# A change to a kernel

A Trainium2 kernel in Tile for eight cores. Each change is traced through the code before it is run; then its result is given, and at the end why.

## The inputs

From the reference program:

~~~python
D_MODEL = 1024
BATCH = 1
SEQ = 1024
DEPTH = 1
D_MIX = D_MODEL
ML_HEADS = 4
ML_DH = 96
ML_W = ML_HEADS * ML_DH
ML_CHUNK = 64
ML_CONV = 4
SB_HEADS = 6
SB_DH = 64
SB_W = SB_HEADS * SB_DH
SB_BLOCK = 128
S5_GROUP_CH = 16
S5_W = D_MIX - ML_W - SB_W
S5_GROUPS = S5_W // S5_GROUP_CH
S5_STATE = 64
S5_DT_MIN = 1e-3
S5_DT_MAX = 1e-1
D_FF = 2816
FFN_CONV = 3
EPS = 1e-6
IN_WIDTHS = (2 * ML_W, ML_W, ML_W, 2 * ML_HEADS, SB_W, SB_W, SB_W, S5_W)
N_IN = 4 * ML_W + 2 * ML_HEADS + 3 * SB_W + S5_W
kernel_name = 'hymba_style_mlstm_stickbreak_s5_hybrid'
_first_inputs = setup_float32
_narrow_inputs = setup_float32
~~~

The reference program's inputs, by name, type and shape, before any split over the cores:

~~~text
x: bfloat16 [1, 1024, 1024]
norm_mix_g: bfloat16 [1, 1024]
w_in: bfloat16 [1, 1024, 2952]
ml_conv_w: bfloat16 [1, 4, 768]
ml_conv_b: bfloat16 [1, 768]
ml_gate_b: bfloat16 [1, 8]
ml_out_g: bfloat16 [1, 4, 96]
sb_q_g: bfloat16 [1, 64]
sb_k_g: bfloat16 [1, 64]
sb_out_g: bfloat16 [1, 6, 64]
s5_a_re: bfloat16 [1, 16, 64]
s5_a_im: bfloat16 [1, 16, 64]
s5_log_dt: bfloat16 [1, 16]
s5_b_re: bfloat16 [1, 16, 64, 16]
s5_b_im: bfloat16 [1, 16, 64, 16]
s5_c_re: bfloat16 [1, 16, 16, 64]
s5_c_im: bfloat16 [1, 16, 16, 64]
s5_d: bfloat16 [1, 16, 16]
s5_glu_w: bfloat16 [1, 256, 256]
s5_glu_b: bfloat16 [1, 256]
s5_out_g: bfloat16 [1, 256]
w_out: bfloat16 [1, 1024, 1024]
norm_ffn_g: bfloat16 [1, 1024]
ffn_w_up: bfloat16 [1, 1024, 5632]
ffn_conv_w: bfloat16 [1, 3, 2816]
ffn_w_down: bfloat16 [1, 2816, 1024]
~~~

## The kernel

This version passes the check below.

~~~python
import math
import concourse.bass as bass
from concourse import mybir
from contextlib import ExitStack
from concourse.masks import make_identity
F32 = mybir.dt.float32
BF = mybir.dt.bfloat16
AF = mybir.ActivationFunctionType
OP = mybir.AluOpType
AX = mybir.AxisListType
CORES = [list(range(8))]
EPS = 1e-6
def input_shard_spec():
    ax = ("core_a", "core_b", "hbm")
    return {k: (None, ax) for k in ("s5_a_re", "s5_a_im", "s5_log_dt", "s5_b_re", "s5_b_im", "s5_c_re", "s5_c_im", "s5_d")}
def kernel(tc, ins, outs):
    nc = tc.nc
    V, A, G, T, S = nc.vector, nc.scalar, nc.gpsimd, nc.tensor, nc.sync
    pid_s = S.partition_id()
    pid_a = A.partition_id()
    pid_a = A.partition_id()
    pid_v = V.partition_id()
    with (
        nc.allow_low_precision("bf16 operands"),
        nc.allow_non_contiguous_dma("weight slices"),
        tc.sbuf_pool(name="c", bufs=1) as C,
        tc.sbuf_pool(name="w", bufs=1) as W,
        tc.psum_pool(name="ps", bufs=1) as PS,
        ExitStack() as stL,
        ExitStack() as ES,
        ExitStack() as stE,
    ):
        E = stE.enter_context(tc.sbuf_pool(name="e", bufs=1))
        L = stL.enter_context(tc.sbuf_pool(name="l", bufs=1, side="right"))
        def big(shape, dt=F32):
            return PS.tile(shape, dt, tag="big", bufs=2, name="big")
        def sm(shape, dt=F32):
            return PS.tile(shape, dt, tag="sm", bufs=4, name="sm")
        x = ins["x"]
        w_in = ins["w_in"][0]
        stG = E.tile([8, 128], BF, name="stG")
        stA = E.tile([32, 128], BF, name="stA")
        stB = W.tile([128, 128], BF, name="stB")
        V.memset(stA[:], 0.0)
        V.memset(stB[:], 0.0)
        xts = [E.tile([128, 2, 1024], BF, name=f"xt{i}") for i in range(4)]
        wc = E.tile([128, 8, 296], BF, name="wc")
        wh = E.tile([128, 8, 224], BF, name="wh")
        ldt = C.tile([1, 2], BF, name="ldt")
        bnat = E.tile([128, 2, 16], BF, name="bnat")
        cnat = E.tile([32, 2, 64], BF, name="cnat")
        gqk = L.tile([128, 2, 64], BF, name="gqk")
        gb = L.tile([128, 8], BF, name="gb")
        glw = W.tile([128, 2, 256], BF, name="glw")
        glb = W.tile([1, 256], BF, name="glb")
        hm_s = pid_s // 2
        hm_a = pid_a // 2
        hs_s = pid_s % 6
        def wcol(off, n):
            return w_in[:, bass.ds(off, n) if not isinstance(off, int) else slice(off, off + n)].rearrange("(k p) n -> p k n", p=128)
        def rows(ap):
            return ap.rearrange("(r c) -> r c", c=128)
        def xsrc(i):
            return x[0, i * 256:(i + 1) * 256, :].rearrange("(t p) n -> p t n", p=128)
        wt_src = [(wc[:, :, 8 + i * 64:72 + i * 64], wcol(hs_s * 64 + (1544 + 384 * i), 64)) for i in range(3)]
        wt_src += [(wc[:, :, 200 + i * 48:248 + i * 48], wcol(pid_s * 48 + (768 + 384 * i), 48)) for i in range(2)]
        wt_src += [(wc[:, :, 0:8], wcol(1536, 8))]
        wh_src = [(wh[:, :, i * 96:96 + i * 96], wcol(hm_s * 96 + 384 * i, 96)) for i in range(2)]
        wh_src += [(wh[:, :, 192:224], wcol(pid_s * 32 + 2696, 32))]
        cwv = ins["ml_conv_w"][0].rearrange("k (a c) -> k a c", a=2)[:, :, bass.ds(hm_a * 96, 96)]
        cbv = ins["ml_conv_b"][:, :].rearrange("k (a c) -> k a c", a=2)[:, :, bass.ds(hm_a * 96, 96)]
        stC = E.tile([5, 2, 96], BF, name="stC")
        small = [(stA[1:2, :], ins["s5_a_re"][:, :, :].rearrange("a g p -> a (g p)")),
                 (stA[2:3, :], ins["s5_a_im"][:, :, :].rearrange("a g p -> a (g p)")),
                 (ldt[:], ins["s5_log_dt"][:, :]),
                 (stA[3:4, 0:32], ins["s5_d"][:, :, :].rearrange("a g p -> a (g p)")),
                 (stC[0:4], cwv), (stC[4:5], cbv)]
        for i, (bn, cn) in enumerate((("s5_b_re", "s5_c_re"), ("s5_b_im", "s5_c_im"))):
            small.append((bnat[:, i, :], ins[bn][0].rearrange("g p h -> (g p) h")))
            small.append((cnat[:, i, :], ins[cn][0].rearrange("g h p -> (g h) p")))
        late = [(gqk[:, 0, :], ins["sb_q_g"][0].partition_broadcast(128)),
                (gqk[:, 1, :], ins["sb_k_g"][0].partition_broadcast(128)),
                (gb[:], ins["ml_gate_b"][0].partition_broadcast(128)),
                (stB[0:8, :], rows(ins["norm_ffn_g"][0, :])),
                (stB[8:11, :], rows(ins["ml_out_g"][0].rearrange("h d -> (h d)"))),
                (stB[11:14, :], rows(ins["sb_out_g"][0].rearrange("h d -> (h d)"))),
                (stB[14:16, :], rows(ins["s5_out_g"][0])),
                (stB[16:82, :], ins["ffn_conv_w"][0].rearrange("k (f c) -> (k f) c", c=128)),
                (glw[:], ins["s5_glu_w"][0].rearrange("(k p) n -> p k n", p=128)),
                (glb[:], ins["s5_glu_b"][:, :])]
        sx = [tc.alloc_semaphore(f"sx{i}") for i in range(4)]
        sg, swt, swh, ssm, slt = [tc.alloc_semaphore(n) for n in ("sg", "swt", "swh", "ssm", "slt")]
        done = {(sx[i], 16): [xts[i]] for i in range(4)}
        done[(sg, 16)] = [stG]
        done[(swt, 16 * 6)] = [wc]
        done[(swh, 16 * 3)] = [wh]
        done[(ssm, 16 * len(small))] = [stA, stC, ldt, bnat, cnat]
        done[(slt, 16 * len(late))] = [gqk, gb, stB, glw, glb]
        with tc.tile_critical(done=done, name="loads"):
            A.dma_start(out=xts[0][:], in_=xsrc(0)).then_inc(sx[0], 16)
            A.dma_start(out=stG[:], in_=rows(ins["norm_mix_g"][0, :])).then_inc(sg, 16)
            for o, src in wt_src:
                S.dma_start(out=o, in_=src).then_inc(swt, 16)
            S.dma_start(out=xts[1][:], in_=xsrc(1)).then_inc(sx[1], 16)
            for o, src in small:
                A.dma_start(out=o, in_=src).then_inc(ssm, 16)
            for o, src in wh_src:
                S.dma_start(out=o, in_=src).then_inc(swh, 16)
            for i in (2, 3):
                S.dma_start(out=xts[i][:], in_=xsrc(i)).then_inc(sx[i], 16)
            for o, src in late:
                S.dma_start(out=o, in_=src).then_inc(slt, 16)
        idb = C.tile([128, 128], BF, name="idb")
        make_identity(nc, idb[:])
        idf = C.tile([128, 128], F32, name="idf")
        V.tensor_copy(idf[:], idb[:])
        nidf = C.tile([128, 128], F32, name="nidf")
        V.tensor_scalar(out=nidf[:], in0=idb[:], scalar1=-1.0, scalar2=None, op0=OP.mult)
        ones = C.tile([128, 128], F32, name="ones")
        V.memset(ones[:], 1.0)
        onesb = C.tile([1, 128], BF, name="onesb")
        V.memset(onesb[:], 1.0)
        nones = C.tile([128, 128], BF, name="nones")
        V.memset(nones[:], -1.0)
        mhalf = C.tile([128, 16], F32, name="mhalf")
        V.memset(mhalf[:], -0.5)
        kvi = E.tile([128, 145], mybir.dt.int32, name="kvi")
        G.iota(kvi[:, 0:9], pattern=[[1, 9]], base=0, channel_multiplier=0)
        G.iota(kvi[:, 9:17], pattern=[[-1, 8]], base=7, channel_multiplier=0)
        G.iota(kvi[:, 17:145], pattern=[[1, 128]], base=0, channel_multiplier=0)
        kv = E.tile([128, 145], F32, name="kv")
        V.tensor_copy(kv[:], kvi[:])
        gm = E.tile([128, 2], F32, name="gm")
        V.memset(gm[:], 0.0)
        V.memset(gm[0:64, 0:1], 1.0)
        V.memset(gm[64:128, 1:2], 1.0)
        tri = C.tile([128, 128], F32, name="tri")
        G.memset(tri[:], 1.0)
        G.affine_select(out=tri[:], in_=tri[:], compare_op=OP.is_ge, fill=0.0, base=0, pattern=[[1, 128]], channel_multiplier=-1)
        ntri = C.tile([128, 128], BF, name="ntri")
        G.memset(ntri[:], -1.0)
        G.affine_select(out=ntri[:], in_=ntri[:], compare_op=OP.is_gt, fill=0.0, base=0, pattern=[[-1, 128]], channel_multiplier=1)
        smask = C.tile([128, 128], BF, name="smask")
        G.memset(smask[:], 0.0)
        G.affine_select(out=smask[:], in_=smask[:], compare_op=OP.is_gt, fill=-30000.0, base=0, pattern=[[1, 128]], channel_multiplier=-1)
        cmask = C.tile([128, 128], BF, name="cmask")
        G.memset(cmask[:], 0.0)
        G.affine_select(out=cmask[:], in_=cmask[:], compare_op=OP.is_ge, fill=-30000.0, base=0, pattern=[[1, 128]], channel_multiplier=-1)
        def rstd(out, ss, n, scale, eps=EPS):
            tmp = C.tile([128, 16], F32, tag="rstdt", name="rstdt", bufs=4)
            G.tensor_scalar(out=tmp[:, :n], in0=ss, scalar1=scale, scalar2=eps, op0=OP.mult, op1=OP.add)
            G.tensor_tensor(out=out, in0=tmp[:, :n], in1=mhalf[:, :n], op=OP.pow)
        def params_g():
            pg = sm([128, 8], BF)
            T.transpose(pg[:], stG[:], idb[0:8, 0:8])
            V.tensor_copy(prmg[:], pg[:])
        def wscale(w):
            for k in range(8):
                V.tensor_scalar(out=w[:, k, :], in0=w[:, k, :], scalar1=prmg[:, k:k + 1], scalar2=None, op0=OP.mult)
        prmg = C.tile([128, 8], F32, name="prmg")
        prmc = C.tile([96, 2, 8], F32, name="prmc")
        prm = C.tile([128, 32], F32, name="prm")
        sp_ = E.tile([128, 24], F32, name="sp_")
        c_ = lambda i: sp_[:, i:i + 1]
        lre, ardt, ft, f8 = c_(0), c_(1), c_(2), c_(3)
        aim = prm[:, 2:3]
        mag = L.tile([128, 17], F32, name="mag")
        trg = L.tile([128, 2, 145], F32, name="trg")
        snt, cst = trg[:, 0, 17:145], trg[:, 1, 17:145]
        def params_s5():
            V.tensor_copy(stA[0:1, :].rearrange("p (g c) -> p g c", g=2), ldt[:].unsqueeze(2).to_broadcast([1, 2, 64]))
            pp = sm([128, 32], BF)
            T.transpose(pp[:], stA[:], idb[0:32, 0:32])
            V.tensor_copy(prm[:], pp[:])
            pc = sm([96, 2, 8], BF)
            for i in range(2):
                T.transpose(pc[:, i, 0:5], stC[:, i, :], idb[0:5, 0:5])
            V.tensor_copy(prmc[:, :, 0:5], pc[:, :, 0:5])
            dt_ = E.tile([128, 1], F32, name="dt_")
            A.activation(dt_[:], prm[:, 0:1], AF.Exp)
            V.tensor_scalar(out=lre, in0=prm[:, 1:2], scalar1=-1e-4, scalar2=None, op0=OP.min)
            V.tensor_tensor(out=ardt, in0=lre, in1=dt_[:], op=OP.mult)
            V.tensor_scalar(out=ft, in0=aim, scalar1=dt_[:, 0:1], scalar2=1.0 / (2 * math.pi), op0=OP.mult, op1=OP.mult)
            MAGIC = 12582912.0
            V.tensor_scalar(out=f8, in0=ft, scalar1=8.0, scalar2=None, op0=OP.mult)
            V.tensor_scalar(out=c_(4), in0=f8, scalar1=MAGIC, scalar2=MAGIC, op0=OP.add, op1=OP.subtract)
            V.tensor_tensor(out=f8, in0=f8, in1=c_(4), op=OP.subtract)
            ang = E.tile([128, 2, 145], F32, name="ang")
            V.tensor_scalar(out=ang[:, 0, 0:17], in0=kv[:, 0:17], scalar1=ft, scalar2=None, op0=OP.mult)
            V.tensor_scalar(out=ang[:, 0, 17:145], in0=kv[:, 17:145], scalar1=f8, scalar2=None, op0=OP.mult)
            V.tensor_scalar(out=ang[:, 1, :], in0=ang[:, 0, :], scalar1=0.25, scalar2=None, op0=OP.add)
            rnd = L.tile([128, 2, 145], F32, tag="sp1", name="rnd")
            V.tensor_scalar(out=rnd[:], in0=ang[:], scalar1=MAGIC, scalar2=MAGIC, op0=OP.add, op1=OP.subtract)
            V.tensor_tensor(out=ang[:], in0=ang[:], in1=rnd[:], op=OP.subtract)
            A.activation(mag[:], kv[:, 0:17], AF.Exp, scale=ardt)
            A.activation(trg[:], ang[:], AF.Sin, scale=6.283185)
        xT = E.tile([128, 8, 1024], BF, name="xT")
        ssx = E.tile([128, 8], F32, name="ssx")
        rx_ = E.tile([128, 8], F32, name="rx_")
        pe = L.tile([128, 8, 136], F32, tag="pe", name="pe")
        vt = L.tile([128, 8, 160], BF, name="vt")
        vv = L.tile([128, 8, 49], BF, name="vv")
        V.memset(vv[:, :, 48:49], 1.0)
        sv = vt[:, :, 0:64]
        qraw = E.tile([96, 1027], BF, name="qraw")
        kraw = E.tile([96, 1027], BF, name="kraw")
        V.memset(qraw[:, 0:3], 0.0)
        V.memset(kraw[:, 0:3], 0.0)
        ut = E.tile([32, 1024], BF, name="ut")
        dg = E.tile([96, 2, 4, 96], BF, name="dg")
        qT = L.tile([96, 1024], BF, name="qT")
        kT = L.tile([96, 1024], BF, name="kT")
        qss = L.tile([128, 16], F32, name="qss")
        qrs = L.tile([128, 16], F32, name="qrs")
        hl = L.tile([128, 2, 8, 2, 64], BF, tag="hl", name="hl")
        sqT = L.tile([128, 1024], BF, tag="sqT", name="sqT")
        skT = L.tile([128, 1024], BF, tag="skT", name="skT")
        gqb = L.tile([128, 64], F32, name="gqb")
        def ssq(t):
            jk = L.tile([128, 1024], BF, tag="sp0", name="jk")
            A.activation(jk[:], xts[t // 2][:, t % 2, :], AF.Square, accum_out=ssx[:, t:t + 1])
            rstd(rx_[:, t:t + 1], ssx[:, t:t + 1], 1, 1.0 / 1024)
        def trp(t):
            tp = sm([128, 8, 128], BF)
            for k in range(8):
                T.transpose(tp[:, k, :], xts[t // 2][:, t % 2, k * 128:(k + 1) * 128], idb[:])
            V.tensor_copy(xT[:, :, t * 128:(t + 1) * 128], tp[:])
        def tokproj(t):
            pt = sm([128, 296])
            for k in range(8):
                T.matmul(pt[:], lhsT=xT[:, k, t * 128:(t + 1) * 128], rhs=wc[:, k, 0:296], start=(k == 0), stop=(k == 7))
            V.tensor_scalar(out=pe[:, t, :], in0=pt[:, 0:136], scalar1=rx_[:, t:t + 1], scalar2=None, op0=OP.mult)
            A.activation(vt[:, t, 0:160], pt[:, 136:296], AF.Copy, scale=rx_[:, t:t + 1])
        rbcs = [None, None]
        pjs = [None, None]
        def rbm(h):
            rb = sm([128, 512])
            for t in range(4):
                T.matmul(rb[:, t * 128:(t + 1) * 128], lhsT=rx_[:, h * 4 + t:h * 4 + t + 1].to_broadcast([128, 128]), rhs=idf[:], start=True, stop=True)
            rbcs[h] = L.tile([128, 512], F32, tag="sp2", name="rbc")
            A.copy(rbcs[h][:], rb[:])
        def chA(h):
            hs = slice(h * 512, (h + 1) * 512)
            pj = pjs[h] = big([128, 2, 512])
            for k in range(8):
                T.matmul(pj[:, 0, :], lhsT=wh[:, k, 96:224], rhs=xT[:, k, hs], start=(k == 0), stop=(k == 7))
            for k in range(8):
                T.matmul(pj[0:96, 1, :], lhsT=wh[:, k, 0:96], rhs=xT[:, k, hs], start=(k == 0), stop=(k == 7))
        def chE(h):
            pj, rbc = pjs[h], rbcs[h]
            hs = slice(h * 512, (h + 1) * 512)
            V.tensor_tensor(out=ut[:, hs], in0=pj[96:128, 0, :], in1=rbc[96:128, :], op=OP.mult)
            V.tensor_tensor(out=kraw[:, 3 + h * 512:515 + h * 512], in0=pj[0:96, 0, :], in1=rbc[0:96, :], op=OP.mult)
            V.tensor_tensor(out=qraw[:, 3 + h * 512:515 + h * 512], in0=pj[0:96, 1, :], in1=rbc[0:96, :], op=OP.mult)
        def conv(h):
            hs = slice(h * 512, (h + 1) * 512)
            for i, (src, dst) in enumerate(((kraw, kT), (qraw, qT))):
                cp = sm([96, 512])
                for j in range(4):
                    T.matmul(cp[:], lhsT=dg[:, 1 - i, j, :], rhs=src[:, h * 512 + j:h * 512 + j + 512], start=(j == 0), stop=(j == 3))
                A.activation(dst[:, hs], cp[:], AF.Silu, bias=prmc[:, 1 - i, 4:5])
        qkv = pe[:, :, 8:136].rearrange("p t (a d) -> p t a d", a=2)
        qrv = qrs[:].rearrange("p (t a) -> p t a", a=2)
        def sbn(h):
            ts = slice(h * 4, h * 4 + 4)
            qsq = L.tile([128, 4, 128], F32, tag="sp1", name="qsq")
            A.activation(qsq[:], pe[:, ts, 8:136], AF.Square)
            V.tensor_reduce(out=qss[:, h * 8:h * 8 + 8], in_=qsq[:].rearrange("p t (a d) -> p (t a) d", a=2), axis=AX.X, op=OP.add)
            rstd(qrs[:, h * 8:h * 8 + 8], qss[:, h * 8:h * 8 + 8], 8, 1.0 / 64)
        def sbe1(h):
            ts = slice(h * 4, h * 4 + 4)
            qf = L.tile([128, 4, 64], F32, tag="sp3", name="qf")
            V.tensor_tensor(out=qf[:], in0=qkv[:, ts, 0, :], in1=qrv[:, ts, 0:1].to_broadcast([128, 4, 64]), op=OP.mult)
            V.tensor_tensor(out=hl[:, 1, ts, 0, :], in0=qkv[:, ts, 1, :], in1=qrv[:, ts, 1:2].to_broadcast([128, 4, 64]), op=OP.mult)
            G.tensor_copy(hl[:, 1, ts, 1, :], hl[:, 1, ts, 0, :])
            V.tensor_tensor(out=qf[:], in0=qf[:], in1=gqb[:].unsqueeze(1).to_broadcast([128, 4, 64]), op=OP.mult)
            V.tensor_copy(hl[:, 0, ts, 0, :], qf[:])
            V.tensor_tensor(out=hl[:, 0, ts, 1, :], in0=qf[:], in1=hl[:, 0, ts, 0, :], op=OP.subtract)
        def sbt(h):
            qtp = sm([128, 2, 4, 128], BF)
            for a in (1, 0):
                for t in range(4):
                    T.transpose(qtp[:, a, t, :], hl[:, a, h * 4 + t].rearrange("p a d -> p (a d)"), idb[:])
            hs = slice(h * 512, (h + 1) * 512)
            A.copy(skT[:, hs], qtp[:, 1].rearrange("p a b -> p (a b)"))
            V.tensor_copy(sqT[:, hs], qtp[:, 0].rearrange("p a b -> p (a b)"))
        pw = E.tile([128, 2, 17], F32, name="pw")
        pim, pre = pw[:, 0, :], pw[:, 1, :]
        bb = E.tile([128, 2, 32], F32, name="bb")
        bpad = E.tile([128, 2, 7, 32], BF, name="bpad")
        V.memset(bpad[:], 0.0)
        cb = E.tile([128, 2, 32], F32, name="cb")
        ee = E.tile([128, 2, 8, 32], BF, name="ee")
        cl = L.tile([128, 2, 16, 32], BF, name="cl")
        V.memset(cl[:, :, 0:7, :], 0.0)
        et = L.tile([128, 2, 2, 128], BF, name="et")
        mt = L.tile([128, 2, 256], BF, name="mt")
        dgd = L.tile([32, 32], BF, name="dgd")
        U = L.tile([128, 2, 128], BF, name="U")
        uv = ut[:].rearrange("p (n t) -> p t n", t=8)
        def s5a():
            V.tensor_tensor(out=pw[:], in0=mag[:].unsqueeze(1).to_broadcast([128, 2, 17]), in1=trg[:, :, 0:17], op=OP.mult)
            lbr1, lbi = c_(5), pim[:, 1:2]
            V.tensor_scalar(out=lbr1, in0=pre[:, 1:2], scalar1=-1.0, scalar2=None, op0=OP.add)
            t6, t7, t8, rden = c_(6), c_(7), c_(8), c_(9)
            V.tensor_tensor(out=t6, in0=lre, in1=lre, op=OP.mult)
            V.tensor_tensor(out=t7, in0=aim, in1=aim, op=OP.mult)
            V.tensor_tensor(out=t8, in0=t6, in1=t7, op=OP.add)
            V.reciprocal(rden, t8)
            cr, ci = c_(10), c_(11)
            V.tensor_tensor(out=c_(12), in0=lbr1, in1=lre, op=OP.mult)
            V.tensor_tensor(out=c_(13), in0=lbi, in1=aim, op=OP.mult)
            V.tensor_tensor(out=c_(14), in0=c_(12), in1=c_(13), op=OP.add)
            V.tensor_tensor(out=cr, in0=c_(14), in1=rden, op=OP.mult)
            V.tensor_tensor(out=c_(15), in0=lbi, in1=lre, op=OP.mult)
            V.tensor_tensor(out=c_(16), in0=lbr1, in1=aim, op=OP.mult)
            V.tensor_tensor(out=c_(17), in0=c_(15), in1=c_(16), op=OP.subtract)
            V.tensor_tensor(out=ci, in0=c_(17), in1=rden, op=OP.mult)
            bm = E.tile([128, 2, 2, 16], F32, name="bm")
            V.tensor_tensor(out=bm[:], in0=bnat[:].unsqueeze(2).to_broadcast([128, 2, 2, 16]),
                            in1=gm[:].unsqueeze(1).unsqueeze(3).to_broadcast([128, 2, 2, 16]), op=OP.mult)
            bmv = bm[:].rearrange("p i g h -> p i (g h)")
            tb = E.tile([128, 2, 32], F32, name="tb")
            V.tensor_scalar(out=tb[:], in0=bmv, scalar1=ci, scalar2=None, op0=OP.mult)
            V.scalar_tensor_tensor(out=bb[:, 0, :], in0=bmv[:, 0, :], scalar=cr, in1=tb[:, 1, :], op0=OP.mult, op1=OP.subtract)
            V.scalar_tensor_tensor(out=bb[:, 1, :], in0=bmv[:, 1, :], scalar=cr, in1=tb[:, 0, :], op0=OP.mult, op1=OP.add)
            V.tensor_copy(bpad[:, :, 3, :], bb[:])
        def s5c():
            cst2 = E.tile([32, 2, 2, 64], BF, name="cst2")
            V.tensor_copy(cst2[:], cnat[:].unsqueeze(2).to_broadcast([32, 2, 2, 64]))
            cps = sm([128, 2, 32], BF)
            for i in range(2):
                T.transpose(cps[:, i, :], cst2[:, i].rearrange("p a b -> p (a b)"), idb[0:32, 0:32])
            V.tensor_tensor(out=cb[:].rearrange("p i (g h) -> p i g h", g=2), in0=cps[:].rearrange("p i (g h) -> p i g h", g=2),
                            in1=gm[:].unsqueeze(1).unsqueeze(3).to_broadcast([128, 2, 2, 16]), op=OP.mult)
        def cmul(out_re, out_im, off, n, z, neg_im, eng):
            tm = [E.tile([128, 9, 32], F32, tag="cm", bufs=3, name="cm") for _ in range(4)]
            pr = pre[:, off:off + n].unsqueeze(2).to_broadcast([128, n, 32])
            pi = pim[:, off:off + n].unsqueeze(2).to_broadcast([128, n, 32])
            zr = z[:, 0, :].unsqueeze(1).to_broadcast([128, n, 32])
            zi = z[:, 1, :].unsqueeze(1).to_broadcast([128, n, 32])
            a, b, c, d = [t[:, :n, :] for t in tm]
            eng.tensor_tensor(out=a, in0=pr, in1=zr, op=OP.mult)
            eng.tensor_tensor(out=b, in0=pi, in1=zi, op=OP.mult)
            eng.tensor_tensor(out=out_re, in0=a, in1=b, op=OP.subtract)
            eng.tensor_tensor(out=c, in0=pr, in1=zi, op=OP.mult)
            eng.tensor_tensor(out=d, in0=pi, in1=zr, op=OP.mult)
            if neg_im:
                V.scalar_tensor_tensor(out=out_im, in0=c, scalar=-1.0, in1=d, op0=OP.mult, op1=OP.subtract)
            else:
                eng.tensor_tensor(out=out_im, in0=c, in1=d, op=OP.add)
        def s5e():
            etp = sm([128, 2, 2, 128], BF)
            for i in range(2):
                for h in range(2):
                    T.transpose(etp[:, i, h, :], ee[:, i, h * 4:h * 4 + 4, :].rearrange("p a b -> p (a b)"), idb[:])
            V.tensor_copy(et[:], etp[:])
        def s5m():
            for h in range(2):
                mp = sm([128, 256])
                n = 0
                for m in range(4):
                    tp = h * 4 + m
                    for i in range(2):
                        T.matmul(mp[:], lhsT=bpad[:, i, 3 - m:7 - m, :].rearrange("p a b -> p (a b)"),
                                 rhs=cl[:, i, 7 - tp:15 - tp, :].rearrange("p a b -> p (a b)"), start=(n == 0), stop=(n == 7))
                        n += 1
                A.copy(mt[:, h, :], mp[:])
        def ucopy():
            for t in range(8):
                o = U[32 * (t % 4):32 * (t % 4) + 32, t // 4, :]
                (V.tensor_copy if t % 2 else A.copy)(o, uv[:, t, :])
        utL = L.tile([32, 1024], BF, tag="utL", name="utL")
        og = L.tile([128, 8, 48], BF, name="og")
        hm_v = pid_v // 2
        gi = L.tile([128, 8], F32, name="gi")
        gf = L.tile([128, 8], F32, name="gf")
        gbs = L.tile([128, 2], F32, name="gbs")
        prmB = C.tile([128, 82], F32, name="prmB")
        MS = ES.enter_context(tc.manual_schedule(engines={mybir.EngineType.PE, mybir.EngineType.Activation, mybir.EngineType.DVE, mybir.EngineType.Pool, mybir.EngineType.SP}))
        xown = W.tile([128, 1024], BF, name="xown")
        S.dma_start(out=xown[:], in_=x[0, bass.ds(pid_s * 128, 128), :])
        wo = []
        for n in range(2):
            won = W.tile([128, 8, 512], BF, tag=f"wo{n}", name=f"wo{n}")
            S.dma_start(out=won[:], in_=ins["w_out"][0, :, n * 512:(n + 1) * 512].rearrange("(k p) n -> p k n", p=128))
            wo.append(won)
        wug = W.tile([128, 8, 2816], BF, name="wug")
        wup = ins["ffn_w_up"][0].rearrange("(k p) n -> p k n", p=128)
        for c in range(4):
            S.dma_start(out=wug[:, :, c * 704:(c + 1) * 704], in_=wup[:, :, c * 704:(c + 1) * 704])
        trp(0)
        trp(1)
        ssq(0)
        ssq(1)
        params_g()
        wscale(wc)
        tokproj(0)
        trp(2)
        ssq(2)
        ssq(3)
        tokproj(1)
        trp(3)
        wscale(wh)
        tokproj(2)
        rbm(0)
        chA(0)
        tokproj(3)
        sbn(0)
        ssq(4)
        params_s5()
        chE(0)
        trp(4)
        trp(5)
        ssq(5)
        V.tensor_scalar(out=gqb[:], in0=gqk[:, 0, :], scalar1=0.125, scalar2=None, op0=OP.mult)
        V.tensor_tensor(out=gqb[:], in0=gqb[:], in1=gqk[:, 1, :], op=OP.mult)
        sbe1(0)
        tokproj(4)
        ssq(6)
        for i in range(2):
            for j in range(4):
                V.tensor_scalar(out=dg[:, i, j, :], in0=idb[0:96, 0:96], scalar1=prmc[:, i, j:j + 1], scalar2=None, op0=OP.mult)
        trp(6)
        tokproj(5)
        ssq(7)
        sbt(0)
        s5a()
        trp(7)
        s5c()
        rbm(1)
        chA(1)
        conv(0)
        cmul(ee[:, 0], ee[:, 1], 9, 8, bb, False, G)
        tokproj(6)
        tokproj(7)
        sbn(1)
        chE(1)
        G.tensor_copy(utL[:], ut[:])
        G.tensor_copy(vv[:, :, 0:48], vt[:, :, 64:112])
        sbe1(1)
        cmul(cl[:, 0, 7:16, :], cl[:, 1, 7:16, :], 0, 9, cb, True, G)
        sbt(1)
        s5e()
        A.activation(og[:], vt[:, :, 112:160], AF.Tanh, scale=0.5)
        conv(1)
        ucopy()
        V.tensor_copy(gi[:].unsqueeze(2), pe[:, :, bass.ds(hm_v, 1)])
        V.tensor_copy(gf[:].unsqueeze(2), pe[:, :, bass.ds(hm_v + 4, 1)])
        V.tensor_copy(gbs[:, 0:1], gb[:, bass.ds(hm_v, 1)])
        V.tensor_scalar(out=gbs[:, 1:2], in0=gb[:, bass.ds(hm_v + 4, 1)], scalar1=-1.0, scalar2=None, op0=OP.mult)
        V.tensor_scalar(out=dgd[:], in0=idb[0:32, 0:32], scalar1=prm[0:32, 3:4], scalar2=None, op0=OP.mult)
        nlf = L.tile([128, 8], F32, name="nlf")
        A.activation(nlf[:], gf[:], AF.Softplus, scale=-1.0, bias=gbs[:, 1:2])
        sps, lss = [None] * 8, [None] * 8
        def sbz(j):
            n0 = 1024 - 128 * j
            zp = big([128, 1024]) if j < 4 else sm([128, 512])
            for c in range(0, n0, 512):
                e = min(c + 512, n0)
                T.matmul(zp[:, c:e], lhsT=skT[:, j * 128:(j + 1) * 128], rhs=sqT[:, j * 128 + c:j * 128 + e], start=True, stop=(c > 0))
            T.matmul(zp[:, 0:128], lhsT=idb[:], rhs=smask[:], start=False, stop=True)
            sp = L.tile([128, n0], F32, tag=f"sp{j}", name=f"sp{j}")
            A.activation(sp[:], zp[:, :n0], AF.Softplus)
            ls = L.tile([128, n0], BF, tag=f"ls{j}", name=f"ls{j}")
            sps[j], lss[j] = sp, ls
            return zp
        def sbl(j, zp):
            V.tensor_tensor(out=lss[j][:], in0=zp[:, :1024 - 128 * j], in1=sps[j][:], op=OP.subtract)
        bu = sm([128, 2, 128])
        for i in range(2):
            for h in range(2):
                T.matmul(bu[:, i, :], lhsT=et[:, i, h, :], rhs=U[:, h, :], start=(h == 0), stop=(h == 1))
        z7 = sbz(7)
        z6 = sbz(6)
        sr = L.tile([128, 6, 128], F32, tag="sr", name="sr")
        V.tensor_tensor(out=sr[:, 0:2, :], in0=bu[:], in1=cst.unsqueeze(1).to_broadcast([128, 2, 128]), op=OP.mult)
        V.tensor_tensor(out=sr[:, 2:4, :], in0=bu[:], in1=snt.unsqueeze(1).to_broadcast([128, 2, 128]), op=OP.mult)
        V.tensor_tensor(out=sr[:, 4, :], in0=sr[:, 0, :], in1=sr[:, 3, :], op=OP.add)
        V.tensor_tensor(out=sr[:, 5, :], in0=sr[:, 1, :], in1=sr[:, 2, :], op=OP.subtract)
        sbl(7, z7)
        sbl(6, z6)
        nle = L.tile([128, 9], F32, name="nle")
        V.memset(nle[:, 0:1], 0.0)
        V.tensor_tensor_scan(out=nle[:, 1:9], data0=ones[:, 0:8], data1=nlf[:], initial=0.0, op0=OP.mult, op1=OP.add)
        z5 = sbz(5)
        z4 = sbz(4)
        nbp = sm([128, 8])
        T.matmul(nbp[:], lhsT=tri[:], rhs=nlf[:], start=True, stop=False)
        T.matmul(nbp[:], lhsT=ones[:], rhs=nle[:, 0:8], start=False, stop=True)
        ws = L.tile([128, 2, 128], F32, name="ws")
        r8 = mag[:, 8:9].to_broadcast([128, 128])
        for i in range(2):
            V.tensor_tensor_scan(out=ws[:, i, :], data0=r8, data1=sr[:, 4 + i, :], initial=0.0, op0=OP.mult, op1=OP.add)
        sbl(5, z5)
        nb = L.tile([128, 8], F32, name="nb")
        V.tensor_copy(nb[:], nbp[:])
        at = L.tile([128, 8], F32, name="at")
        V.scalar_tensor_tensor(out=at[:], in0=gi[:], scalar=gbs[:, 0:1], in1=nb[:], op0=OP.add, op1=OP.add)
        z3 = sbz(3)
        atp = sm([8, 128])
        T.transpose(atp[:], at[:], idf[:])
        sq = sr
        V.tensor_tensor(out=sq[:, 0:2, :], in0=ws[:], in1=cst.unsqueeze(1).to_broadcast([128, 2, 128]), op=OP.mult)
        V.tensor_tensor(out=sq[:, 2:4, :], in0=ws[:], in1=snt.unsqueeze(1).to_broadcast([128, 2, 128]), op=OP.mult)
        loc = L.tile([8, 128], F32, name="loc")
        V.tensor_tensor_scan(out=loc[:], data0=ones[0:8, :], data1=atp[:], initial=0.0, op0=OP.mult, op1=OP.max)
        z2 = sbz(2)
        lst = sm([1, 8])
        T.transpose(lst[:], loc[:, 127:128], idf[0:8, 0:8])
        st = L.tile([128, 2, 128], BF, name="st")
        V.memset(st[:, :, 0:1], 0.0)
        V.tensor_tensor(out=st[:, 0, 1:128], in0=sq[:, 0, 0:127], in1=sq[:, 3, 0:127], op=OP.subtract)
        V.tensor_tensor(out=st[:, 1, 1:128], in0=sq[:, 1, 0:127], in1=sq[:, 2, 0:127], op=OP.add)
        sbl(4, z4)
        car = L.tile([1, 9], F32, name="car")
        V.memset(car[:, 0:1], 0.0)
        V.tensor_tensor_scan(out=car[:, 1:9], data0=ones[0:1, 0:8], data1=lst[:], initial=0.0, op0=OP.mult, op1=OP.max)
        s5m()
        crp = sm([128, 2, 16])
        T.matmul(crp[:, 0, 0:9], lhsT=ones[0:1, :], rhs=car[:], start=True, stop=True)
        T.transpose(crp[:, 1, 0:8], loc[:], idf[0:8, 0:8])
        sbl(3, z3)
        crb = L.tile([128, 9], F32, name="crb")
        V.tensor_copy(crb[:], crp[:, 0, 0:9])
        Mt = L.tile([128, 8], F32, name="Mt")
        V.tensor_tensor(out=Mt[:], in0=crp[:, 1, 0:8], in1=crb[:, 0:8], op=OP.max)
        ex = L.tile([128, 4, 8], F32, name="ex")
        V.tensor_tensor(out=ex[:, 0], in0=at[:], in1=crb[:, 1:9], op=OP.subtract)
        V.tensor_tensor(out=ex[:, 1], in0=crb[:, 0:8], in1=Mt[:], op=OP.subtract)
        V.tensor_tensor(out=ex[:, 2], in0=nb[:], in1=Mt[:], op=OP.subtract)
        V.tensor_tensor(out=ex[:, 3], in0=crb[:, 0:8], in1=crb[:, 1:9], op=OP.subtract)
        sbl(2, z2)
        z1 = sbz(1)
        ktp = sm([128, 8, 96], BF)
        for t in range(8):
            T.transpose(ktp[:, t, :], kT[:, t * 128:(t + 1) * 128], idb[0:96, 0:96])
        kTok = L.tile([128, 8, 96], BF, name="kTok")
        V.tensor_copy(kTok[:], ktp[:])
        z0 = sbz(0)
        sbl(1, z1)
        sbl(0, z0)
        dmp = [sm([128, 4, 128]) for _ in range(2)]
        for t in range(8):
            o = dmp[t // 4][:, t % 4, :]
            T.matmul(o, lhsT=Mt[:, t:t + 1].to_broadcast([128, 128]), rhs=nidf[:], start=True, stop=False)
            T.matmul(o, lhsT=idf[:], rhs=at[:, t:t + 1].to_broadcast([128, 128]), start=False, stop=False)
            T.matmul(o, lhsT=idb[:], rhs=cmask[:], start=False, stop=True)
        yp = big([32, 8, 128])
        uvL = utL[:].rearrange("p (n t) -> p t n", t=8)
        for t in range(8):
            ops = [(mt[:, 0, t * 32:t * 32 + 32], U[:, 0, :])]
            if t >= 4:
                ops.append((mt[:, 1, t * 32:t * 32 + 32], U[:, 1, :]))
            ops += [(dgd[:], uvL[:, t, :])]
            ops += [(cl[:, i, 8 + t, :], st[:, i, :]) for i in range(2)]
            for n, (l, r) in enumerate(ops):
                T.matmul(yp[:, t, :], lhsT=l, rhs=r, start=(n == 0), stop=(n == len(ops) - 1))
        yg = L.tile([32, 1024], BF, tag="utL", name="yg")
        A.activation(yg[:].rearrange("p (n t) -> p t n", t=8), yp[:], AF.Gelu_apprx_tanh)
        A.activation(ex[:], ex[:], AF.Exp)
        ddpj = L.tile([128, 2, 8, 128], BF, tag="hl", name="ddpj")
        dd, pj = ddpj[:, 0], ddpj[:, 1]
        for i in range(2):
            A.activation(dd[:, 4 * i:4 * i + 4], dmp[i][:], AF.Exp)
        ytp = sm([128, 8, 32], BF)
        for t in range(8):
            T.transpose(ytp[:, t, :], yg[:, t * 128:(t + 1) * 128], idb[0:32, 0:32])
        send5 = C.tile([128, 8, 32], BF, name="send5")
        V.tensor_copy(send5[:], ytp[:])
        rx5 = C.tile([128, 8, 32], BF, name="rx5")
        rxm = C.tile([128, 8, 50], BF, name="rxm")
        rxs = C.tile([128, 8, 64], BF, name="rxs")
        def a2a(dst, src):
            with tc.collective(replica_groups=CORES, shared_outs=[dst[:]], sems=1) as cc:
                (recv,) = cc.sems
                cc.remote_dma_broadcast_einops(dst[:], src[:], remote_sem=recv, rearrange="R p S f -> S p R f")
                cc.wait_inc(recv, 16, acquire=[dst[:]])
        a2a(rx5, send5)
        ajs = [None] * 8
        def ep_(j):
            n0 = 1024 - 128 * j
            ep = big([128, 1024])
            for c in range(0, n0, 512):
                e = min(c + 512, n0)
                T.matmul(ep[:, c:e], lhsT=idb[:], rhs=lss[j][:, c:e], start=True, stop=False)
                js = [i for i in range(j + 1, 8) if (i - j) * 128 < e]
                T.matmul(ep[:, c:e], lhsT=ntri[:], rhs=sps[j][:, c:e].bitcast(BF)[:, 1::2], start=False, stop=(not js))
                for i in js:
                    lo = max((i - j) * 128, c)
                    T.matmul(ep[:, lo:e], lhsT=nones[:], rhs=sps[i][:, lo - (i - j) * 128:e - (i - j) * 128].bitcast(BF)[:, 1::2], start=False, stop=(i == js[-1]))
            aj = L.tile([128, n0], BF, tag=f"ls{j}", name=f"aj{j}")
            A.activation(aj[:], ep[:, :n0], AF.Exp)
            ajs[j] = aj
        scp = big([128, 8, 128])
        for t in range(8):
            T.matmul(scp[:, t, :], lhsT=kT[:, t * 128:(t + 1) * 128], rhs=qT[:, t * 128:(t + 1) * 128], start=True, stop=True)
        ve = L.tile([128, 8, 49], BF, name="ve")
        V.tensor_tensor(out=ve[:], in0=vv[:], in1=ex[:, 0].unsqueeze(2).to_broadcast([128, 8, 49]), op=OP.mult)
        dC = sm([96, 8, 49])
        for t in range(7):
            T.matmul(dC[:, t, :], lhsT=kTok[:, t, :], rhs=ve[:, t, :], start=True, stop=True)
        V.tensor_tensor(out=pj, in0=scp[:], in1=dd, op=OP.mult)
        ep_(0)
        Cs = L.tile([96, 7, 49], F32, tag="sqT", name="Cs")
        V.tensor_copy(Cs[:, 0, :], dC[:, 0, :])
        for t in range(1, 7):
            V.scalar_tensor_tensor(out=Cs[:, t, :], in0=Cs[:, t - 1, :], scalar=ex[0:96, 3, t:t + 1], in1=dC[:, t, :], op0=OP.mult, op1=OP.add)
        Cb = L.tile([96, 7, 49], BF, name="Cb")
        V.tensor_copy(Cb[:], Cs[:])
        hpA = sm([128, 8, 64])
        for t in range(8):
            T.matmul(hpA[:, t, 0:49], lhsT=pj[:, t, :], rhs=vv[:, t, :], start=True, stop=True)
        ep_(1)
        hpB = sm([128, 8, 64])
        for t in range(1, 8):
            T.matmul(hpB[:, t, 0:49], lhsT=qT[:, t * 128:(t + 1) * 128], rhs=Cb[:, t - 1, :], start=True, stop=True)
        SC = 96.0 ** -0.5
        dn = L.tile([128, 8], F32, name="dn")
        hn = L.tile([128, 8, 49], F32, tag="skT", name="hn")
        V.memset(hn[:, 0, :], 0.0)
        V.tensor_tensor(out=hn[:, 1:8, :], in0=hpB[:, 1:8, 0:49], in1=ex[:, 1, 1:8].unsqueeze(2).to_broadcast([128, 7, 49]), op=OP.mult)
        V.tensor_tensor(out=hn[:], in0=hn[:], in1=hpA[:, :, 0:49], op=OP.add)
        ep_(2)
        A.activation(dn[:].unsqueeze(2), hn[:, :, 48:49], AF.Abs, scale=SC)
        V.tensor_tensor(out=dn[:], in0=dn[:], in1=ex[:, 2], op=OP.max)
        V.reciprocal(dn[:], dn[:])
        hhq = L.tile([128, 2, 8, 48], F32, tag="sr", name="hhq")
        hh, hq = hhq[:, 0], hhq[:, 1]
        V.scalar_tensor_tensor(out=hh, in0=hn[:, :, 0:48], scalar=SC, in1=dn[:].unsqueeze(2).to_broadcast([128, 8, 48]), op0=OP.mult, op1=OP.mult)
        G.tensor_tensor(out=hq, in0=hh, in1=hh, op=OP.mult)
        hss = L.tile([128, 8], F32, name="hss")
        sendm = C.tile([128, 8, 50], BF, name="sendm")
        V.scalar_tensor_tensor(out=sendm[:, :, 0:48], in0=og[:], scalar=1.0, in1=hh, op0=OP.add, op1=OP.mult)
        V.tensor_reduce(out=hss[:], in_=hq, axis=AX.X, op=OP.add)
        V.tensor_copy(sendm[:, :, 48:49], hss[:].unsqueeze(2))
        V.tensor_tensor(out=sendm[:, :, 49:50], in0=hss[:].unsqueeze(2), in1=sendm[:, :, 48:49], op=OP.subtract)
        a2a(rxm, sendm)
        def glu1():
            V.tensor_copy(y5[:].rearrange("p (r d) -> p r d", r=8), rx5[:])
            yt = sm([128, 2, 128], BF)
            for k in range(2):
                T.transpose(yt[:, k, :], y5[:, k * 128:(k + 1) * 128], idb[:])
            V.tensor_copy(yT[:], yt[:])
        def glu2():
            gp = sm([128, 256])
            T.matmul(gp[:], lhsT=onesb[:], rhs=glb[:], start=True, stop=False)
            for k in range(2):
                T.matmul(gp[:], lhsT=yT[:, k, :], rhs=glw[:, k, :], start=False, stop=(k == 1))
            A.activation(th[:], gp[:], AF.Tanh, scale=0.5)
            V.scalar_tensor_tensor(out=h5[:], in0=th[:], scalar=1.0, in1=y5[:], op0=OP.add, op1=OP.mult)
        def glu3():
            A.activation(j5[:], h5[:], AF.Square, accum_out=s5s[:])
            rstd(r5[:], s5s[:], 1, 0.25 / 256)
            V.tensor_scalar(out=mix[:, 384:640], in0=h5[:], scalar1=r5[:, 0:1], scalar2=0.5, op0=OP.mult, op1=OP.mult)
        y5 = C.tile([128, 256], BF, name="y5")
        yT = C.tile([128, 2, 128], BF, name="yT")
        th = C.tile([128, 256], F32, name="th")
        h5 = C.tile([128, 256], F32, name="h5")
        j5 = C.tile([128, 256], BF, name="j5")
        s5s = C.tile([128, 1], F32, name="s5s")
        r5 = C.tile([128, 1], F32, name="r5")
        mix = C.tile([128, 640], BF, name="mix")
        ep_(3)
        op_ = sm([128, 8, 64])
        def av(t):
            for j in range(t + 1):
                T.matmul(op_[:, t, :], lhsT=ajs[j][:, (t - j) * 128:(t - j + 1) * 128], rhs=sv[:, j, :], start=(j == 0), stop=(j == t))
        oss = L.tile([128, 8], F32, name="oss")
        ors = L.tile([128, 8], F32, name="ors")
        oq = L.tile([128, 8, 64], F32, tag="pe", name="oq")
        sends = C.tile([128, 8, 64], BF, name="sends")
        def onorm(a, b):
            A.activation(oq[:, a:b], op_[:, a:b], AF.Square)
            V.tensor_reduce(out=oss[:, a:b], in_=oq[:, a:b], axis=AX.X, op=OP.add)
            rstd(ors[:, a:b], oss[:, a:b], b - a, 1.0 / 64)
        def osend(a, b):
            V.tensor_tensor(out=sends[:, a:b], in0=op_[:, a:b], in1=ors[:, a:b].unsqueeze(2).to_broadcast([128, b - a, 64]), op=OP.mult)
        ep_(4)
        av(0)
        av(1)
        glu1()
        ep_(5)
        av(2)
        av(3)
        ep_(6)
        glu2()
        ep_(7)
        onorm(0, 4)
        av(4)
        av(5)
        av(6)
        av(7)
        osend(0, 4)
        onorm(4, 8)
        glu3()
        osend(4, 8)
        a2a(rxs, sends)
        mss = C.tile([128, 4], F32, name="mss")
        V.tensor_reduce(out=mss[:], in_=rxm[:, :, 48:50].rearrange("p (h a) c -> p h a c", a=2), axis=AX.XY, op=OP.add)
        mrs = C.tile([128, 4], F32, name="mrs")
        rstd(mrs[:], mss[:], 4, 4.0 / 96, 4 * EPS)
        for a in range(2):
            V.tensor_tensor(out=mix[:, 0:384].rearrange("p (h a d) -> p h a d", h=4, a=2)[:, :, a, :], in0=rxm[:, a::2, 0:48],
                            in1=mrs[:].unsqueeze(2).to_broadcast([128, 4, 48]), op=OP.mult)
        ppb = sm([128, 128], BF)
        T.transpose(ppb[:], stB[:], idb[:])
        V.tensor_copy(prmB[:], ppb[:, 0:82])
        mxa = sm([128, 5, 128], BF)
        for i, c in enumerate((0, 128, 256, 384, 512)):
            T.transpose(mxa[:, i, :], mix[:, c:c + 128], idb[:])
        mxTa = C.tile([128, 5, 128], BF, name="mxTa")
        V.tensor_tensor(out=mxTa[:, 0:3], in0=mxa[:, 0:3], in1=prmB[:, 8:11].unsqueeze(2).to_broadcast([128, 3, 128]), op=OP.mult)
        V.tensor_tensor(out=mxTa[:, 3:5], in0=mxa[:, 3:5], in1=prmB[:, 14:16].unsqueeze(2).to_broadcast([128, 2, 128]), op=OP.mult)
        xp = big([128, 1024])
        for n in range(2):
            for i, k in enumerate((0, 1, 2, 6, 7)):
                T.matmul(xp[:, n * 512:(n + 1) * 512], lhsT=mxTa[:, i, :], rhs=wo[n][:, k, :], start=(i == 0), stop=False)
        sbm = C.tile([128, 384], BF, name="sbm")
        V.tensor_copy(sbm[:].rearrange("p (r d) -> p r d", r=6), rxs[:, 0:6, :])
        mxb = sm([128, 3, 128], BF)
        for i in range(3):
            T.transpose(mxb[:, i, :], sbm[:, i * 128:(i + 1) * 128], idb[:])
        mxTb = C.tile([128, 3, 128], BF, name="mxTb")
        V.tensor_tensor(out=mxTb[:], in0=mxb[:], in1=prmB[:, 11:14].unsqueeze(2).to_broadcast([128, 3, 128]), op=OP.mult)
        for n in range(2):
            for i in range(3):
                T.matmul(xp[:, n * 512:(n + 1) * 512], lhsT=mxTb[:, i, :], rhs=wo[n][:, 3 + i, :], start=False, stop=(i == 2))
        stE.close()
        stL.close()
        D = stE.enter_context(tc.sbuf_pool(name="d", bufs=1, reuse_waits="tile"))
        L = stL.enter_context(tc.sbuf_pool(name="l2", bufs=1, side="right", reuse_waits="tile"))
        wuv = D.tile([128, 8, 2816], BF, name="wuv")
        V.memset(wuv[0:1, 0, 0:1], 0.0)
        for c in range(4):
            S.dma_start(out=wuv[:, :, c * 704:(c + 1) * 704], in_=wup[:, :, 2816 + c * 704:2816 + (c + 1) * 704])
        wd = L.tile([128, 22, 1024], BF, name="wd")
        wdn = ins["ffn_w_down"][0].rearrange("(f p) n -> p f n", p=128)
        for n in range(2):
            for c in range(0, 22, 11):
                S.dma_start(out=wd[:, c:c + 11, n * 512:(n + 1) * 512], in_=wdn[:, c:c + 11, n * 512:(n + 1) * 512])
        x2b = L.tile([128, 1024], BF, name="x2b")
        jk2 = L.tile([128, 1024], BF, name="jk2")
        s2 = C.tile([128, 2], F32, name="s2")
        h2T = L.tile([128, 8, 128], BF, name="h2T")
        for n in range(2):
            cs_ = slice(n * 512, (n + 1) * 512)
            V.tensor_tensor(out=x2b[:, cs_], in0=xp[:, cs_], in1=xown[:, cs_], op=OP.add)
            A.activation(jk2[:, cs_], x2b[:, cs_], AF.Square, accum_out=s2[:, n:n + 1])
            h2p = sm([128, 4, 128], BF)
            for k in range(4):
                T.transpose(h2p[:, k, :], x2b[:, n * 512 + k * 128:n * 512 + (k + 1) * 128], idb[:])
            V.tensor_tensor(out=h2T[:, n * 4:n * 4 + 4], in0=h2p[:], in1=prmB[:, n * 4:n * 4 + 4].unsqueeze(2).to_broadcast([128, 4, 128]), op=OP.mult)
        x2 = L.tile([128, 1024], F32, name="x2")
        V.tensor_tensor(out=s2[:, 0:1], in0=s2[:, 0:1], in1=s2[:, 1:2], op=OP.add)
        r2 = C.tile([128, 1], F32, name="r2")
        rstd(r2[:], s2[:, 0:1], 1, 1.0 / 1024)
        V.tensor_tensor(out=x2[:], in0=xp[:], in1=xown[:], op=OP.add)
        rbs = C.tile([128, 128], F32, name="rbs")
        gbuf = D.tile([128, 22, 130], BF, name="gbuf")
        groups = [(f, min(f + 4, 22)) for f in range(0, 22, 4)]
        def up(w, f0, f1):
            ps = sm([128, 4, 128])
            for f in range(f0, f1):
                for k in range(8):
                    T.matmul(ps[:, f - f0, :], lhsT=w[:, k, f * 128:(f + 1) * 128], rhs=h2T[:, k, :], start=(k == 0), stop=(k == 7))
            return ps
        cw = lambda k, f: prmB[:, 16 + k * 22 + f:17 + k * 22 + f]
        ca = D.tile([128, 22, 128], BF, name="ca")
        for f0, f1 in groups:
            ps = up(wug, f0, f1)
            if f0 == 0:
                rb2 = sm([128, 128])
                T.matmul(rb2[:], lhsT=r2[:].to_broadcast([128, 128]), rhs=idf[:], start=True, stop=True)
                A.copy(rbs[:], rb2[:])
            V.tensor_tensor(out=gbuf[:, f0:f1, 2:130], in0=ps[:, 0:f1 - f0, :], in1=rbs[:].unsqueeze(1).to_broadcast([128, f1 - f0, 128]), op=OP.mult)
            for f in range(f0, f1):
                t0 = C.tile([128, 126], F32, tag="cv", name="cv", bufs=4)
                A.activation(t0[:], gbuf[:, f, 4:130], AF.Copy, scale=cw(2, f))
                V.scalar_tensor_tensor(out=t0[:], in0=gbuf[:, f, 3:129], scalar=cw(1, f), in1=t0[:], op0=OP.mult, op1=OP.add)
                V.scalar_tensor_tensor(out=ca[:, f, 2:128], in0=gbuf[:, f, 2:128], scalar=cw(0, f), in1=t0[:], op0=OP.mult, op1=OP.add)
        hal = C.tile([128, 22, 2], BF, name="hal")
        G.tensor_copy(hal[:], gbuf[:, :, 128:130])
        halo = C.tile([128, 9, 44], BF, name="halo")
        G.memset(halo[:, 0, :], 0.0)
        with tc.collective(replica_groups=CORES, shared_outs=[halo[:, 1:9, :]], sems=1) as cc:
            (recv,) = cc.sems
            cc.remote_dma_broadcast_einops(halo[:, 1:9, :], hal[:].rearrange("p f t -> p (f t)"), remote_sem=recv, repeat="R p c -> S p R c")
            cc.wait_inc(recv, 16, acquire=[halo[:, 1:9, :]])
        V.tensor_copy(gbuf[:, :, 0:2], halo[:, bass.ds(pid_v, 1), :].rearrange("p o (f t) -> p (o f) t", t=2))
        wb = lambda k: prmB[:, 16 + k * 22:38 + k * 22].unsqueeze(2).to_broadcast([128, 22, 2])
        c0 = C.tile([128, 3, 22, 2], F32, name="c0")
        for k in range(3):
            V.tensor_tensor(out=c0[:, k], in0=gbuf[:, :, k:k + 2], in1=wb(k), op=OP.mult)
        V.tensor_tensor(out=c0[:, 0], in0=c0[:, 0], in1=c0[:, 1], op=OP.add)
        V.tensor_tensor(out=ca[:, :, 0:2], in0=c0[:, 0], in1=c0[:, 2], op=OP.add)
        for f0, f1 in groups:
            ps = up(wuv, f0, f1)
            A.activation(ca[:, f0:f1, :], ca[:, f0:f1, :], AF.Silu)
            V.tensor_tensor(out=ca[:, f0:f1, :], in0=ca[:, f0:f1, :], in1=ps[:, 0:f1 - f0, :], op=OP.mult)
        dp = big([128, 1024])
        yo = L.tile([128, 1024], BF, name="yo")
        for n in range(2):
            cs_ = slice(n * 512, (n + 1) * 512)
            for f in range(22):
                T.matmul(dp[:, cs_], lhsT=ca[:, f, :], rhs=wd[:, f, cs_], start=(f == 0), stop=(f == 21))
            V.scalar_tensor_tensor(out=yo[:, cs_], in0=dp[:, cs_], scalar=r2[:, 0:1], in1=x2[:, cs_], op0=OP.mult, op1=OP.add)
            ev = W.tile([128, 8, 512], BF, name=f"ev{n}", tag=f"wo{n}")
            with tc.collective(replica_groups=CORES, shared_outs=[ev[:]], sems=1) as cc:
                (recv,) = cc.sems
                cc.remote_dma_broadcast_einops(ev[:], yo[:, cs_], remote_sem=recv, repeat="R p f -> S p R f")
                cc.wait_inc(recv, 16, acquire=[ev[:]])
            S.dma_start(out=outs[0][0][:, cs_].rearrange("(r p) f -> p r f", p=128), in_=ev[:])
~~~

## The check

Each version is built for the chip and then run in the instruction-level simulator with its race detector on. The run must end, and the outputs must be finite and agree with the reference within bounds. A version can fail by a data race, a semaphore race, a deadlock, NaN or inf, wrong values, a read of memory that it has not written, or a refusal by the build. The simulator fills memory that was never written with NaN and refuses most reads of bytes that still belong to an earlier tile. Tile gives a tile its slot at its first write; tiles of one tag take their slots in the order in which the code first writes them, while other ready work may be reordered; a deadlock over slots is found when the kernel is built.

## Change 1, to the kernel above

~~~diff
--- before.py
+++ after.py
@@ -377,6 +377,12 @@
         gf = L.tile([128, 8], F32, name="gf")
         gbs = L.tile([128, 2], F32, name="gbs")
         prmB = C.tile([128, 82], F32, name="prmB")
+        wz = C.tile([128, 128], BF, name="wz")
+        V.memset(wz[:], 0.0)
+        def warm(n):
+            wp = sm([128, 4, 128])
+            for i in range(n):
+                T.matmul(wp[:], lhsT=wz[:, 0:128], rhs=wz[:].unsqueeze(1).to_broadcast([128, 4, 128]), start=True, stop=True)
         MS = ES.enter_context(tc.manual_schedule(engines={mybir.EngineType.PE, mybir.EngineType.Activation, mybir.EngineType.DVE, mybir.EngineType.Pool, mybir.EngineType.SP}))
         xown = W.tile([128, 1024], BF, name="xown")
         S.dma_start(out=xown[:], in_=x[0, bass.ds(pid_s * 128, 128), :])
@@ -389,56 +395,57 @@
         wup = ins["ffn_w_up"][0].rearrange("(k p) n -> p k n", p=128)
         for c in range(4):
             S.dma_start(out=wug[:, :, c * 704:(c + 1) * 704], in_=wup[:, :, c * 704:(c + 1) * 704])
+        warm(8)
         trp(0)
         trp(1)
         ssq(0)
+        params_g()
         ssq(1)
-        params_g()
         wscale(wc)
+        params_s5()
+        s5c()
         tokproj(0)
+        ssq(2)
         trp(2)
-        ssq(2)
         ssq(3)
         tokproj(1)
         trp(3)
         wscale(wh)
         tokproj(2)
+        ssq(4)
+        trp(4)
+        tokproj(3)
         rbm(0)
+        sbn(0)
         chA(0)
-        tokproj(3)
-        sbn(0)
-        ssq(4)
-        params_s5()
-        chE(0)
-        trp(4)
+        s5a()
+        cmul(ee[:, 0], ee[:, 1], 9, 8, bb, False, G)
         trp(5)
         ssq(5)
         V.tensor_scalar(out=gqb[:], in0=gqk[:, 0, :], scalar1=0.125, scalar2=None, op0=OP.mult)
         V.tensor_tensor(out=gqb[:], in0=gqb[:], in1=gqk[:, 1, :], op=OP.mult)
+        ssq(6)
+        tokproj(4)
         sbe1(0)
-        tokproj(4)
-        ssq(6)
+        chE(0)
+        trp(6)
+        ssq(7)
+        tokproj(5)
         for i in range(2):
             for j in range(4):
                 V.tensor_scalar(out=dg[:, i, j, :], in0=idb[0:96, 0:96], scalar1=prmc[:, i, j:j + 1], scalar2=None, op0=OP.mult)
-        trp(6)
-        tokproj(5)
-        ssq(7)
+        trp(7)
         sbt(0)
-        s5a()
-        trp(7)
-        s5c()
+        tokproj(6)
+        tokproj(7)
+        sbn(1)
         rbm(1)
         chA(1)
         conv(0)
-        cmul(ee[:, 0], ee[:, 1], 9, 8, bb, False, G)
-        tokproj(6)
-        tokproj(7)
-        sbn(1)
+        sbe1(1)
         chE(1)
         G.tensor_copy(utL[:], ut[:])
         G.tensor_copy(vv[:, :, 0:48], vt[:, :, 64:112])
-        sbe1(1)
         cmul(cl[:, 0, 7:16, :], cl[:, 1, 7:16, :], 0, 9, cb, True, G)
         sbt(1)
         s5e()
@@ -452,6 +459,11 @@
         V.tensor_scalar(out=dgd[:], in0=idb[0:32, 0:32], scalar1=prm[0:32, 3:4], scalar2=None, op0=OP.mult)
         nlf = L.tile([128, 8], F32, name="nlf")
         A.activation(nlf[:], gf[:], AF.Softplus, scale=-1.0, bias=gbs[:, 1:2])
+        stE.close()
+        D = stE.enter_context(tc.sbuf_pool(name="d", bufs=1, reuse_waits="tile"))
+        wuv = D.tile([128, 8, 2816], BF, name="wuv")
+        for c in range(4):
+            S.dma_start(out=wuv[:, :, c * 704:(c + 1) * 704], in_=wup[:, :, 2816 + c * 704:2816 + (c + 1) * 704])
         sps, lss = [None] * 8, [None] * 8
         def sbz(j):
             n0 = 1024 - 128 * j
@@ -726,15 +738,10 @@
         for n in range(2):
             for i in range(3):
                 T.matmul(xp[:, n * 512:(n + 1) * 512], lhsT=mxTb[:, i, :], rhs=wo[n][:, 3 + i, :], start=False, stop=(i == 2))
-        stE.close()
         stL.close()
-        D = stE.enter_context(tc.sbuf_pool(name="d", bufs=1, reuse_waits="tile"))
         L = stL.enter_context(tc.sbuf_pool(name="l2", bufs=1, side="right", reuse_waits="tile"))
-        wuv = D.tile([128, 8, 2816], BF, name="wuv")
-        V.memset(wuv[0:1, 0, 0:1], 0.0)
-        for c in range(4):
-            S.dma_start(out=wuv[:, :, c * 704:(c + 1) * 704], in_=wup[:, :, 2816 + c * 704:2816 + (c + 1) * 704])
         wd = L.tile([128, 22, 1024], BF, name="wd")
+        V.memset(wd[0:1, 0, 0:1], 0.0)
         wdn = ins["ffn_w_down"][0].rearrange("(f p) n -> p f n", p=128)
         for n in range(2):
             for c in range(0, 22, 11):
~~~

### Trace

1. Hunks in order.
 - New `wz` (C, 256 bytes per partition) and helper `warm`, which takes one `sm` slot.
 - `warm(8)` is called first. `params_s5`, `s5c`, `s5a` and the first `cmul` move earlier. `ssq`, `trp`, `tokproj`, `rbm`, `sbn`, `chA`, `chE` and `sbe1` are permuted, touching tags `sm`, `big`, `rstdt` and `sp0` to `sp3`.
 - `stE.close()`, pool `d`, `wuv` and its four DMAs move to just after `nlf`, ahead of `sbz`.
 - The `wuv` memset goes. A one-element memset of `wd` comes in, and only `stL.close()` stays at the old place.

2. `warm(8)`: `wp` is [128,4,128] fp32, 2048 bytes, one bank. Banks are 2×2 for `big` plus 4×1 for `sm`, which is 8. Both operands are bf16 in SBUF and `V.memset(wz[:], 0.0)` precedes them. All eight matmuls have `start=True` and write 512 columns. Nobody reads `wp`, so its slot waits only on the last matmul. This closes.

3. Do the early parameters have their inputs? `params_s5` reads `stA`, `ldt`, `stC`, `kv` and `idb`. The first three come under `done[(ssm, ...)]`, and the others are written before the schedule. `s5c` reads `cnat` and `gm`, also written. `s5a` reads `mag`, `trg` and `bnat`. `mag` and `trg` come from `params_s5`, now well before it. `cmul` into `ee` needs `pw` and `bb`, both written by `s5a`, directly above. No input is missing.

4. Slots, first trips: the `sm` order is wp, tp0, tp1, pg, then pp in wp's slot, pc after tp0, cps after tp1, and pt0 after pg. Each release is a V copy written before the new claimant. Tag `cm` has three buffers for four tiles: `d` takes a's slot after the subtract that reads `a`, and that subtract precedes the multiply writing `d`. No cycle appears.

5. Middle trip: `rbm(0)` reads `rx_` 0..3, set by `ssq(0..3)`. `chA(0)` follows `trp(3)` and `wscale(wh)`. `chE(0)` now follows `sbe1(0)`, still ahead of `rbm(1)`, which reuses `sp2`. `qsq` takes `sp1` after `rnd`, whose last read is in `params_s5`.
 Last trip: `trp(7)` and `ssq(7)` precede `rbm(1)` and `chA(1)`. `conv(0)` has `dg` and `chE(0)`. `sbe1(1)` follows `sbn(1)`. The utL copy still follows `chE(1)`. The permutation holds.

6. Does E have readers after the moved close? `xT`, `wc`, `wh`, `rx_`, `qraw`, `kraw` and `dg` end with `conv(1)`. `ut` ends with `ucopy` and the utL copy. `ee` ends with `s5e`, and `cb` with the second `cmul`. `cst`, `snt` and `mag` are in L, and `prm` is in C. What remains is `bpad = E.tile([128, 2, 7, 32], BF, name="bpad")`. Its reader `s5m()` stands after `car`, below the close: `T.matmul(mp[:], lhsT=bpad[:, i, 3 - m:7 - m, :]...`. So 16 matmuls read a tile whose pool is closed.

7. Do its bytes fall under `wuv`? `wuv` takes 8·2816·2 = 45056 bytes. Slots come at first write, and `V.memset(bpad[:], 0.0)` runs before the manual schedule, while `xT`, `ut` and `dg` are first written inside it. Ahead of `bpad` stand about 27 KiB of loads and constants plus 4108 bytes of `qraw` and `kraw`, so it would start near 31 KiB, inside `wuv`. If addresses follow the `tile()` calls instead, it starts near 52 KiB, beyond `wuv`. The printed lines do not fix the layout.

8. What orders DMA and read? `s5m` never reads `wuv`, so no data edge joins them. A release that covers readers traced later would make the DMA wait for `s5m`. A release made at close would not, and the matmuls would then read bytes handed to `wuv`.

9. Space: D needs 45056+5720+5632 = 56408 bytes, against about 59.5 KB for E, so the early pool does not outgrow E. The `wd` memset is one bf16 zero on V, covered by the later load of column 0. The lost `wuv` memset carried no data, since the four DMAs fill all 2816 columns.

10. The permutation, `warm` and the space hold. The one fault found is `bpad`, owned by the closed E and read by `s5m` after `wuv` has claimed that region. The forecast is a refused read of memory that no longer belongs to its tile. Some chance of passing remains if releases wait for later readers or the layout spares `bpad`.

Verdict before the run: it reads memory that it has not written, or goes out of bounds (chance of passing: 32 in 100).

### Result

The version passed the check.

## Why change 1 passed

A near version was refused by the build:

~~~text
ValueError: Not enough space for pool "l" with 64.375 kb per partition, max_allocated=0 in MemoryType.SB. There was 64.1875 kb per partition left
Pool allocated at kernel.py:34
~~~

From that version to this one:

~~~diff
--- before.py
+++ after.py
@@ -378,10 +378,10 @@
         gbs = L.tile([128, 2], F32, name="gbs")
         prmB = C.tile([128, 82], F32, name="prmB")
-        wz = C.tile([128, 512], BF, name="wz")
+        wz = C.tile([128, 128], BF, name="wz")
         V.memset(wz[:], 0.0)
         def warm(n):
-            wp = sm([128, 512])
+            wp = sm([128, 4, 128])
             for i in range(n):
-                T.matmul(wp[:], lhsT=wz[:, 0:128], rhs=wz[:], start=True, stop=True)
+                T.matmul(wp[:], lhsT=wz[:, 0:128], rhs=wz[:].unsqueeze(1).to_broadcast([128, 4, 128]), start=True, stop=True)
         MS = ES.enter_context(tc.manual_schedule(engines={mybir.EngineType.PE, mybir.EngineType.Activation, mybir.EngineType.DVE, mybir.EngineType.Pool, mybir.EngineType.SP}))
         xown = W.tile([128, 1024], BF, name="xown")
~~~

The place that certainly could break is space. `wz` is the new tile in the long-lived pool `c`, which stays open beside `w`, `e` and the right-hand pool `l`. At 512 bf16 columns it took 1024 bytes per partition, and the build refused pool `l`: 64.375 kb needed, 64.1875 left, 0.1875 short. `wz = C.tile([128, 128], BF, name="wz")` takes 256 bytes. The 768 bytes returned are 0.75 kb, so 64.9375 kb remain and 0.5625 kb is spare, provided the allocator rounds neither size. The matmul keeps its 512 columns because `wz[:].unsqueeze(1).to_broadcast([128, 4, 128])` repeats the 128. The output `[128, 4, 128]` is 2048 bytes, one PSUM bank, the limit the PSUM page gives for one matmul. The deciding rule, that the open pools must fit together, comes from the message.

`bpad` is the other risk: `s5m` reads it after `stE.close()`. The pass shows no harmful overlap in the simulator. Two explanations fit: `wuv` occupies the first 45056 bytes while `bpad`, laid out by `tile()` order, starts at about 51872; or `bpad` lies under `wuv` and the DMAs wait for that reader. The run does not separate them. The previous kernel closed `e` after `s5m`, so the question did not arise there. On a chip: not run.

The trace in hindsight. Steps 7, 8 and 10 turned an open question into the forecast. Step 7 found a layout that spares `bpad` and step 8 a release that protects it, yet step 10 ranked the refused read first. It assumed that `stE.close()` drops readers written later. The `tile()`-order layout and the possible wait for the later reader were both reasons to keep the refused read below a pass.

Step 9 compared only `d` with `e`, about 56.4 against 59.5 thousand bytes, and step 10 said that space holds. Neither counted the growth of `c` from `wz` while `e` and `l` are both open, which is the limit the near version hit by 0.1875 kb. Adding the printed tiles of all four pools would have exposed the thin margin. Step 7's "near 52 KiB" is 51872 bytes, about 50.7 KiB; its conclusion that this lies beyond `wuv` is unchanged. Step 4 says that each release is a V copy, which is false for `wp`: nobody copies it, and as step 2 says its slot waits only on the last of its own matmuls. That still precedes `pp`, so no cycle follows.

To carry over. When a change adds a tile to a pool that stays open throughout, add up every pool open at the fullest moment, not only the pool being replaced. When a pool is closed before the last reader of one of its tiles, leave the verdict open unless layout or release rule is shown.
